# A change to a kernel

A Trainium2 kernel in raw Bass. Each change is traced through the code before it is run; then its result is given, and at the end why.

## The inputs

From the reference program:

~~~python
D_MODEL = 1024
BATCH = 1
SEQ = 512
DEPTH = 1
MIX_A = D_MODEL // 2
MIX_B = D_MODEL - MIX_A
CHUNK = 128
A_GROUPS = 4
A_GROUP_DIM = MIX_A // A_GROUPS
B_HEAD_DIM = 64
B_HEADS = MIX_B // B_HEAD_DIM
LORA_W = 64
LORA_A = 64
LORA_G = 160
RWKV_COLS = 3 * MIX_B + LORA_W + LORA_A + LORA_G
IN_COLS = 2 * MIX_A + RWKV_COLS
FFN_HIDDEN = ((8 * D_MODEL + 3 * 256 - 1) // (3 * 256)) * 256
ALPHA = (2 * DEPTH) ** 0.25
BETA = (8 * DEPTH) ** -0.25
LN_EPS = 1e-5
GN_EPS = 64e-5
D_MIX = D_MODEL
D_NSA = D_MIX // 2
D_CONV = D_MIX - D_NSA
HEAD_DIM = 64
N_HEADS = D_NSA // HEAD_DIM
N_KV = 2
REP = N_HEADS // N_KV
KV_W = N_KV * HEAD_DIM
N_GATES = 3 * N_HEADS
D_IN = D_NSA + 6 * KV_W + N_GATES + 3 * D_CONV
L_CMP = 32
S_CMP = 16
L_SLC = 64
N_SEL = 16
WINDOW = 512
Q_BLOCK = 128
CMP_HIDDEN = 256
CONV_W = 3
D_FF = 2816
N_BUCKETS = 32
MAX_DIST = 128
RMS_EPS = 1e-6
NEG = -1e30
FORCE_BONUS = 1e4
_drawn_inputs = setup_inputs
def setup_inputs(seed=0):
    out = dict(first_inputs(seed))
    for name, value in second_inputs(seed + 1).items():
        if name != "x":
            out[name + "_2"] = value
    return out
def setup_inputs(seed=0):
    import zlib
    import numpy as np
    out = dict(_drawn_inputs(seed))
    spreads = {}
    factors = {'b_ada': 2.867,
     'sg_ln_g': 8.0,
     'sg_ln_b': 38.459,
     'b_s': 4.264,
     'w_up': 7.739,
     'a0': 8.0,
     'k_k': 36.487,
     'k_a': 8.0,
     'lnx_g': 8.0,
     'lnx_b': 40.588,
     'pe_cmp_k_2': 3.769}
    for name, (base, spread) in spreads.items():
        noise = np.random.default_rng([zlib.crc32(name.encode()), seed]).standard_normal(out[name].shape)
        drawn = base * np.exp(spread * noise) if base else spread * noise
        out[name] = jnp.asarray(drawn.astype(out[name].dtype))
    for name, factor in factors.items():
        out[name] = (out[name] * factor).astype(out[name].dtype)
    return out
~~~

## The kernel

This version passes the check below. Parts that the changes do not touch are left out, as marked.

~~~python
import math
import numpy as np
import concourse.bass as bass
from concourse import mybir
F32 = mybir.dt.float32
F32R = mybir.dt.float32r
ACT = mybir.ActivationFunctionType
ALU = mybir.AluOpType
AX_X = mybir.AxisListType.X
P = 128
SEQ = 512
TT = SEQ // P
DM = 1024
KC = DM // P
MIX = 512
# ... lines 16 to 25 left out
N_HEADS, N_KV, REP = 8, 2, 4
L_CMP, S_CMP = 32, 16
N_CMP = (SEQ - L_CMP) // S_CMP + 1
CMP_HID = 256
# ... lines 30 to 45 left out
def shape_constants():
# ... lines 47 to 49 left out
        at, n = CONSTS[name]
# ... lines 51 to 59 left out
    put("ident64", (np.arange(P)[:, None] % HD) == np.arange(HD)[None, :])
    dist = (SEQ - 1) - np.arange(SEQ)
    exact = N_BUCKETS // 2
    d = np.maximum(dist, 0)
    df = np.maximum(d, 1).astype(np.float32)
    scaled = np.log(df / np.float32(exact)) / np.float32(math.log(MAX_DIST / exact))
    large = exact + (scaled * np.float32(N_BUCKETS - exact)).astype(np.int32)
    bucket = np.where(d < exact, d, np.minimum(large, N_BUCKETS - 1))
    c[:N_BUCKETS, CONSTS["onehot"][0]:][:, :SEQ] = bucket[None, :] == np.arange(N_BUCKETS)[:, None]
# ... lines 69 to 72 left out
def weight_units():
    base = 2 * MIX
    lora = base + 3 * MIX
    win = [("lora0", ((lora, 256),)), ("k0", ((base + MIX, 256),)), ("lora1", ((lora + 160, 128),)),
           ("k1", ((base + MIX + 256, 256),))]
    win += [(f"r{j}", ((base + 256 * j, 256),)) for j in range(2)]
# ... lines 79 to 89 stand in the diff
        units += second[:n]
        second = second[n:]
    units += gates[0]
    units += [(f"out1_{n}", "w_out", 2 * n * P, 2, ((0, DM),)) for n in range(4)]
    for m in range(FT):
        units.append((f"up1_{m}", "w_ffn_in", 0, KC, ((m * P, P), (FFN + m * P, P))))
        if m - 1 in GATE_AT:
            units.append(gates[1][GATE_AT.index(m - 1)])
    for n in range(FT // 2):
        units.append((f"down1_{n}", "w_ffn_out", 2 * n * P, 2, ((0, DM),)))
    kv = MIX
    win2 = [("cmp", ((kv, 256),)), ("slc", ((kv + 256, 256),)), ("gates", ((kv + 768, 24),)), ("win", ((kv + 512, 256),))]
# ... lines 102 to 104 left out
    units += [(name, "w_in_2", 0, KC, ranges) for name, ranges in win2]
    units += [(f"out2_{n}", "w_out_2", 2 * ((n + 2) % 4) * P, 2, ((0, DM),)) for n in range(4)]
    units += [(f"up2_{m}", "w_ffn_up_2", 0, KC, ((m * P, P), (FFN + m * P, P))) for m in range(FT)]
    units += [(f"down2_{n}", "w_ffn_down_2", 2 * n * P, 2, ((0, DM),)) for n in range(FT // 2)]
    return units
UNITS = weight_units()
# ... lines 111 to 120 left out
class Order:
    def __init__(self, eng, own):
        self.eng, self.own, self.count, self.last = eng, own, {}, None
    def done(self, ins, sem=None):
        sem = self.own if sem is None else sem
        self.count[sem.name] = self.count.get(sem.name, 0) + 1
        ins.then_inc(sem, 1)
        self.last = (sem, self.count[sem.name])
    def settle(self):
        self.eng.wait_ge(*self.last)
    def step(self, ins, sem=None):
        self.done(ins, sem)
        self.settle()
# ... lines 134 to 140 left out
    def add(self, name, bank=None, dve=0, act=0, unit=None):
        if bank is None:
            bank = self.shared[self.turn % len(self.shared)]
            self.turn += 1
        before = {e: self.drains[e][bank] for e in self.drains}
        if unit is None:
            self.fills[bank] += 1
        self.drains["dve"][bank] += dve
        self.drains["act"][bank] += act
        after = {e: self.drains[e][bank] for e in self.drains}
        by = "filled" if unit is None else "unit_used"
        count = self.fills[bank] if unit is None else SPLIT_AT[UNIT_AT[unit]] + 1
        self.of[name] = (bank, count, before, after, by)
def plan_banks():
    b = Banks()
    turn = [0]
    def dense(name, drains):
        pair = 4 if name in ("up1_0", FIRST_UNITS[0]) else 2 * (turn[0] % 2)
        turn[0] += 1
        for j, drain in enumerate(drains):
            b.add((name, j), pair + j, unit=name if j == len(drains) - 1 else None, **drain)
    def dense_rows(name, last_unit, act=0):
        for t in range(TT):
# ... lines 164 to 170 stand in the diff
        dense(name, drains=[dict(dve=1, act=1)] * (1 if name == "lora1" else 2))
        if name == "k0":
            b.add("bias", act=1)
        for step in EARLY.get(name, ()):
            plan_prep(b, *step)
    for name in ("pv0", "pv1", "pu0", "pu1"):
        dense(name, drains=[dict(act=1)] * 2)
        for step in EARLY.get(name, ()):
# ... lines 179 to 203 left out
        for i, bank in enumerate((pair, pair + 1, 2 - pair, 3 - pair)):
            b.add((stage, 0, i), bank, **drains)
        for i, bank in enumerate((4, 5, 6, 7) if stage == "h4" else (pair, pair + 1, 6, 7)):
# ... lines 207 to 218 left out
    for name, at, drain in (("z", 0, dict(act=1)), ("a", 0, dict(act=1)), ("kk", 6, dict(dve=1)),
                            ("bonus", 13, dict(dve=1)), ("g", 13, dict(act=1))):
# ... lines 221 to 305 left out
BEHIND = 3
# ... lines 307 to 349 left out
def build(nc, src, out):
# ... lines 351 to 354 left out
    def place(name, shape, dt=F32, at=None):
        size = (4 * int(np.prod(shape[1:])) + 31) // 32 * 32
        if at is None:
            at = byte["at"]
            byte["at"] += size
        t = nc.alloc_sbuf_tensor_at(name, list(shape), dt, offset=at)
        return t, at + size
    def sem(name):
        return ctx.enter_context(nc.semaphore(name))
# ... lines 364 to 372 left out
    acc, _ = place("acc", [P, 2 * DM])
# ... lines 374 to 376 left out
    affine, _ = place("affine", [P, 4, KC])
    gate_cols, _ = place("gate_columns", [P, 2, KC])
    modc, _ = place("mod_columns", [P, 2 * KC])
# ... lines 380 to 388 left out
    arena = (byte["at"] + 511) // 512 * 512
    nxt = arena
    def here(name, shape, dt=F32):
        nonlocal nxt
        t, nxt = place(name, shape, dt, nxt)
        return t
# ... lines 395 to 400 stand in the diff
    masks = here("masks", [P, 4 * CH])
    mask_de = here("mask_de", [P, 2, CH])
    ident64 = here("ident64", [P, HD])
    restart = here("restart", [P, SEQ])
# ... lines 405 to 412 stand in the diff
    sg_g = here("sg_g", [P, MIX])
    sg_b = here("sg_b", [P, MIX])
    gm_end = nxt
    pair_at = nxt
    def operand_buffers(p):
        return {"ar": here(f"ar{p}", [P, 2, SEQ]), "bt": here(f"bt{p}", [P, SEQ]), "kt": here(f"kt{p}", [P, SEQ])}
# ... lines 419 to 424 stand in the diff
    row_a, _ = place("row_a", [P, DM], F32, pair_at)
    row_b, _ = place("row_b", [P, DM], F32, pair_at + 4096)
    up, z = place("up", [P, P], F32, pair_at + 8192)
    grow, z = place("grow", [N_HEADS, GRID], F32, z)
    assert z <= pair_at + 12288 <= pair_end
    onehot, z = place("onehot", [P, SEQ], F32, pair_at + 16384)
    relb, _ = place("relb", [P, N_HEADS], F32, z)
    assert pair_end <= nc.sbuf_usable_end, (pair_end, nc.sbuf_usable_end)
    nxt = gm_at
    gts = here("gts", [P, 2, SEQ // CH, HD])
    hs = here("hs", [P, SEQ // CH, 2, HD])
    assert nxt <= gm_end
    nxt = slots_at
    operands += [operand_buffers(p) for p in (2, 3)]
    set_at = slots_at + 2 * 8192
    assert nxt <= set_at
# ... lines 441 to 443 left out
        for name, shape in (("blk", blk_shape), ("nde", [P, 2, 2, TT, CH]), ("vt", [P, TT, P]), ("dur", dur_shape), ("z0", z_shape)):
# ... lines 445 to 453 left out
    nxt = arena
    xn2, _ = place("xn2", [P, TT, DM], F32, nxt)
    w1 = here("w1", [P, L_CMP // 2, CMP_HID])
# ... lines 457 to 465 left out
    strip = here("strip", [P, N_HEADS, SEQ])
# ... lines 467 to 483 left out
    assert nxt <= nc.sbuf_usable_end, nxt
    scores = [acc[:, SEQ * j:SEQ * j + SEQ] for j in range(3)] + [kvc[:, 0, :]]
    raw_hidden = acc[:, 3 * SEQ:3 * SEQ + CMP_HID]
    probsT = [acc[:, 3 * SEQ:4 * SEQ], sc4[:], turned_probs[:, 0, :], turned_probs[:, 1, :]]
    before_turn = {n: acc[:, SEQ * j:SEQ * j + SEQ] for j, n in enumerate(("slc", "win", "gates"))}
    row3, z = place("row3", [P, DM], F32, arena + 4 * TT * DM)
    rms_t, z = place("rms_t", [P, DM], F32, z)
    row4, z = place("row4", [P, DM], F32, act_at)
    diag, _ = place("diag", [P, TT, P], F32, arena + 6 * TT * DM)
    rms_t2, z = place("rms_t2", [P, DM], F32, z)
# ... lines 494 to 498 left out
    drained = {"dve": [sem(f"dve_drained{i}") for i in range(8)],
               "act": [sem(f"act_drained{i}") for i in range(8)]}
    raw_landed = [sem(f"raw_landed{i}") for i in range(RAW)]
# ... lines 502 to 509 stand in the diff
                             "y_hi", "y_lo_first", "y_lo", "y_lo_last", "gates_ready", "var1", "root1", "xn2_ready", "affine2", "hid_hi_ready",
                             "hid_ready", "var2", "root2", "offset_ready", "ss3", "root3", "xn3_ready", "grow_ready", "strip_ready", "blk_ready", "hc_ready", "low_ready",
                             "zeroed", "cmp_scaled", "exp_done", "gate_ready", "o_ready", "upper_free", "y2_hi", "y2_lo", "squares_ready",
# ... lines 513 to 515 left out
    def bank(name):
        return banks[job(name)[0]]
    def claim(pe, name):
        b, _, before, _, _ = job(name)
# ... lines 520 to 525 left out
    def await_full(eng, name):
        eng.wait_ge(*full_sem(name))
    def await_drained(eng, name, by):
        b, _, _, after, _ = job(name)
        eng.wait_ge(drained[by][b], after[by])
    def await_part(eng, name, by, n):
        b, _, before, _, _ = job(name)
# ... lines 533 to 536 left out
        b, _, _, after, _ = job(name)
        return drained[by][b], after[by]
    def drain(name, by):
        return drained[by][job(name)[0]]
    def raw_ready(eng, n):
        eng.wait_ge(raw_landed[n % RAW], 16 * (n // RAW + 1))
    def col(name, j=0):
        return pc[:, COLS[name] + j:COLS[name] + j + 1]
# ... lines 545 to 555 left out
        at, n = CONSTS[name]
# ... lines 557 to 559 left out
    def second_act(act, a, convert, affine_half, square_x, root_x, scaled_x):
        act.wait_ge(load["strip0"], 16)
        act.dma_start(strip[:], bass.AP(scratch.tensor, P - 1, [[GRID - 1, P], [P * GRID, N_HEADS], [1, SEQ]])).then_inc(load["strip"], 16)
        act.dma_start(w2k[:], src["w2k"]).then_inc(load["tabs"], 16)
        act.dma_start(w2v[:], src["w2v"]).then_inc(load["tabs"], 16)
        act.dma_start(w1[:], src["w1"][0]).then_inc(load["w1"], 16)
# ... lines 566 to 569 left out
        def compress_first(kv):
            await_full(act, ("raw_hidden", kv))
            a.done(act.activation(raw_hidden, bank(("raw_hidden", kv))[:, 0:CMP_HID], ACT.Copy), drain(("raw_hidden", kv), "act"))
            if kv == "k":
                act.dma_start(w1[:], src["w1"][1]).then_inc(load["w1"], 16)
# ... lines 575 to 590 left out
        for name in FIRST_UNITS:
# ... lines 592 to 596 left out
            if name in ("cmp", "q0", "q1"):
                for j in range(2):
                    await_full(act, (name, j))
                    if name == "cmp":
                        a.done(act.activation(kvc[:, j, :], bank((name, j))[:], ACT.Copy), drain((name, j), "act"))
                        continue
                    for g in range(N_KV):
                        rows = head_of(g)
                        a.done(act.activation(q2[rows, 2 * int(name[1]) + j + REP * g, :], bank((name, j))[rows, :], ACT.Copy,
                                              scale=-(HD ** -0.5)), drain((name, j), "act"))
            elif name in ("slc", "win"):
                keys = ksl if name == "slc" else kwn
                await_full(act, (name, 0))
                for g in range(N_KV):
                    for half in (g, 1 - g):
                        a.done(act.activation(keys[0][head_of(half), g, :], b0[head_of(g), :], ACT.Copy), drain((name, 0), "act"))
                await_full(act, (name, 1))
                a.done(act.activation(before_turn[name], bank((name, 1))[:], ACT.Copy), drain((name, 1), "act"))
# ... lines 615 to 627 left out
        for n, unit in enumerate(SLOT_UNITS):
            convert()
            for slot in slots_of(n):
                if 0 <= slot - 3 < len(ITEMS):
# ... lines 632 to 641 left out
                    a.done(act.activation(to, bank(("turn2", item))[:, 0:w], ACT.Copy), drain(("turn2", item), "act"))
                if 0 <= slot < len(ITEMS):
# ... lines 644 to 647 left out
                    else:
                        a.step(act.activation(scores[x][:, 0:w], scores[x][:, 0:w], ACT.Exp, bias=low[:, x:x + 1],
                                              scale=-1.0, accum_out=den[:, x:x + 1]), S["exp_done"])
                if slot - 4 in PAIR_END:
                    name = ("values", slot - 4)
                    await_full(act, name)
                    a.done(act.activation(out_hi[:, PAIR_END.index(slot - 4), :], bank(name)[:], ACT.Copy), drain(name, "act"))
            if unit[:2] == "cg":
                for j in range(2):
                    await_full(act, (unit, j))
                    a.done(act.activation(cgT[:, 2 * int(unit[2]) + j, :], bank((unit, j))[:], ACT.Copy), drain((unit, j), "act"))
# ... lines 659 to 662 left out
        act.dma_start(row3[:], src["mix_post"].partition_broadcast(P)).then_inc(load["rows3"], 16)
        def squares_of_rows(stage, e, t, temp):
            first, second = squares[:, 2 * t:2 * t + 1], squares[:, 2 * t + 1:2 * t + 2]
            for j, total in enumerate((first, second)):
                await_full(act, (stage, t, j))
                a.step(act.activation(temp[:, 0:SEQ], bank((stage, t, j))[:], ACT.Square, accum_out=total), drain((stage, t, j), "act"))
# ... lines 669 to 701 left out
        for n in range(FT // 2):
            if n < FT // 2 - 2:
                convert()
            if n == 0:
                await_full(act, (f"up2_{FT - 1}", 1))
                act.dma_start(row4[:], src["ffn_post"].partition_broadcast(P)).then_inc(load["rows4"], 16)
# ... lines 708 to 710 left out
    def second_dve(dve, d, ts, tt, stt, affine_lo_half, inverse_x, low_part, low_quarter):
        V = dve
# ... lines 713 to 755 left out
        dve.wait_ge(load["strip"], 16)
# ... lines 757 to 770 left out
        def scaled(item):
# ... lines 772 to 774 left out
            ts(probs, probs, weights4[:, x:x + 1], gate[:, i, 3 * h + part:3 * h + part + 1], ALU.mult, ALU.mult, sem=S["weight_ready"])
# ... lines 776 to 797 left out
        def head_scores(slot, h, i):
# ... lines 799 to 802 left out
            d.step(V.tensor_tensor_reduce(out=scores[x][:, 0:w], in0=bank(("scores", slot))[:, 0:w],
                                          in1=strip[:, h, at:at + w], scale=1.0, scalar=3e38, op0=ALU.add, op1=ALU.min,
                                          accum_out=low[:, x:x + 1]), drain(("scores", slot), "dve"))
# ... lines 806 to 845 left out
        def add_rms(stage, e, t, row, between=()):
# ... lines 847 to 856 left out
        def last_rows(t):
# ... lines 858 to 861 left out
            for j in range(2):
# ... lines 863 to 866 left out
                else:
                    at = DM * (t % 2) + SEQ * j
                    stt(acc[:, at:at + SEQ], bank(name)[:], rstd[:, t:t + 1], row4[:, h], ALU.mult, ALU.mult, sem=drain(name, "dve"))
        low_part("out2_3")
        dve.wait_ge(load["rows3"], 16)
# ... lines 872 to 892 left out
        dve.wait_ge(load["rows4"], 16)
        for t in range(TT):
            last_rows(t)
    def second_pe(pe, three, next_unit, dense_feature, dense_token, dense_rows, dense_halves, fill):
        def compress_first(kv):
            j = "kv".index(kv)
            pe.wait_ge(load["w1"], 16 * (j + 1))
            pe.wait_ge(load["tabs"], 32)
# ... lines 901 to 1001 left out
        def attention_beside(n):
            slots, first = slots_of(n), 0 if n else BEHIND
# ... lines 1004 to 1026 left out
    def finish(sp):
        for t in range(TT - 1):
            sp.wait_ge(S["added"], 2 * t + 2)
            sp.dma_start(out[0, tok(t), :], xres[:, t, :]).then_inc(load["out"], 16)
        t = TT - 1
        sp.wait_ge(S["added"], 2 * t + 1)
        sp.dma_start(out[0, tok(t), 0:SEQ], xres[:, t, 0:SEQ]).then_inc(load["out"], 16)
        await_drained(sp, ("ff2", t, 1), "dve")
        sp.dma_start(out[0, tok(t), SEQ:DM], xres[:, t, SEQ:DM]).then_inc(load["out"], 16)
        sp.wait_ge(load["out"], 16 * (TT + 1))
    @block.sync
    def _(sp):
        sp.dma_start(pc[:], src["params"]).then_inc(load["params"], 16)
# ... lines 1040 to 1045 stand in the diff
                if m in SPLIT_AT:
                    sp.wait_ge(lo_ready, SPLIT_AT[m] + 1)
                else:
                    sp.wait_ge(ada_used, m + 1 - sum(1 for i in SPLIT_UNITS if i < m))
            sp.dma_start(raw[n % RAW][:, :UNIT_SIZE[n]],
# ... lines 1051 to 1057 stand in the diff
                sp.dma_start(row_b[:], src["emb_ln_b"].partition_broadcast(P)).then_inc(load["rows0"], 16)
            elif UNITS[n][0] == "k1":
                sp.dma_start(wup[:], src["lora_up"]).then_inc(load["masks"], 16)
                sp.dma_start(gup[:], src["g_up_pad"]).then_inc(load["masks"], 16)
                sp.dma_start(masks[:], const("mask_s")).then_inc(load["masks"], 16)
# ... lines 1063 to 1068 stand in the diff
                sp.dma_start(sg_g[:], src["sg_ln_g"].partition_broadcast(P)).then_inc(load["gmlp"], 16)
                sp.dma_start(sg_b[:], src["sg_ln_b"].partition_broadcast(P)).then_inc(load["gmlp"], 16)
        finish(sp)
    def prep_side(o, p, part):
# ... lines 1073 to 1075 left out
        def times(out, x, y, sem=None):
# ... lines 1077 to 1102 left out
    def _(pool):
        o = Order(pool, pool_step)
        def split(units):
            for n in units:
                i, size = SPLIT_AT[n], UNIT_SIZE[n]
                if n in BY_VECTOR:
                    continue
                if i and SPLIT_UNITS[i - 1] in BY_VECTOR:
                    pool.wait_ge(lo_ready, i)
# ... lines 1112 to 1117 stand in the diff
                prep_side(o, *args)
            elif kind == "stage" and args[0] == "s":
                p = args[1]
                d = sets[p % 2]
# ... lines 1122 to 1144 left out
    def _(act):
        a = Order(act, act_step)
        at = [0]
        def convert():
# ... lines 1149 to 1151 left out
            if UNITS[n][0][:6] == "down1_":
                act.wait_ge(S["gated"], int(UNITS[n][0][6:]) + 1)
# ... lines 1154 to 1157 left out
            a.done(act.activation(whi[i % SPLIT][:, :UNIT_SIZE[n]], raw[n % RAW][:, :UNIT_SIZE[n]], ACT.Copy),
                   hi_ready)
        act.wait_ge(load["params"], 16)
        a.done(act.activation(pc[:, COLS["c"]:COLS["c"] + KC], pc[:, COLS["c"]:COLS["c"] + KC], ACT.Silu), S["silu_c"])
        act.wait_ge(S["eps_ready"], 1)
        def vector_row():
            for j in range(2):
                await_full(act, ("c_row", j))
                a.done(act.activation(c_row[:, SEQ * j:SEQ * j + SEQ], bank(("c_row", j))[:], ACT.Copy), drain(("c_row", j), "act"))
        def root_of_variance(t, n):
            act.wait_ge(S["var1"], n + 1)
            a.done(act.activation(rstd[:, t:t + 1], mv[:, t, 1:2], ACT.Sqrt, bias=eps[:, 0:1]), S["root1"])
        def normalise(n, t, sem):
# ... lines 1171 to 1177 stand in the diff
                   drain(("h1", k), "act"))
            a.done(act.activation(act_hi[:, k, :], full, ACT.Copy), drain(("h1", k), "act"))
        root_of_variance(0, 0)
        root_of_variance(1, 1)
        normalise(0, 0, S["xn_ready"])
        root_of_variance(2, 2)
        normalise(0, 1, S["xn_ready"])
        convert()
        root_of_variance(3, 3)
        normalise(0, 2, S["xn_ready"])
        vector_row()
        normalise(0, 3, S["xn_ready"])
# ... lines 1190 to 1193 left out
        def unshifted(name, j, dest, mu):
            await_full(act, (name, j))
            a.done(act.activation(dest, bank((name, j))[:], ACT.Copy, scale=omu[:, mu:mu + 1]), drain((name, j), "act"))
        def prep_act(p, part):
# ... lines 1198 to 1200 left out
            if part == 0:
                if p == 0:
                    act.wait_ge(S["rows_free"], 1)
                elif p == 1:
                    act.wait_ge(load["once"], 16)
# ... lines 1206 to 1228 left out
            elif part == 13:
                await_full(act, ("g", p))
                a.done(act.activation(kT[:, p, :], bank(("g", p))[:], ACT.Copy), drain(("g", p), "act"))
        def bias_rows():
            await_full(act, "bias")
            a.step(act.activation(grow[:, 0:SEQ], bank("bias")[0:N_HEADS, :], ACT.Copy, scale=-1.0), drain("bias", "act"))
            act.wait_ge(S["future_ready"], 1)
            act.dma_start(rows_once, grow[:]).then_inc(load["once"], 16)
        def spread_rows():
            act.wait_ge(load["once"], 16)
            act.dma_start(scratch, rows_once.unsqueeze(1).to_broadcast([N_HEADS, P, GRID])).then_inc(load["strip0"], 16)
        for name, previous in zip(W_IN1, ("", *W_IN1)):
# ... lines 1241 to 1244 left out
            if name in ("lora0", "lora1"):
# ... lines 1246 to 1248 left out
                if name == "lora1":
                    convert()
                    act.wait_ge(S["shift_ready"], 3)
# ... lines 1252 to 1276 left out
        def chunk_act(stage, p):
            d = sets[p % 2]
            def copy(o, name, i):
                a.done(act.activation(o, i, ACT.Copy), drain(name, "act"))
# ... lines 1281 to 1315 left out
        def norm_act(p, part):
# ... lines 1317 to 1323 left out
            elif part == 6:
                await_full(act, ("yt", p))
                a.done(act.activation(turned_y[q][:], bank(("yt", p))[:], ACT.Identity, bias=col("lnx_b", p),
                                      scale=col("lnx_g", p)), drain(("yt", p), "act"))
# ... lines 1328 to 1355 left out
        act.dma_start(row_a[:], src["ln1_g"].partition_broadcast(P)).then_inc(load["rows1"], 16)
        act.dma_start(row_b[:], src["ln1_b"].partition_broadcast(P)).then_inc(load["rows1"], 16)
# ... lines 1358 to 1375 left out
        act.wait_ge(S["affine1"], 1)
# ... lines 1377 to 1386 left out
        def ffn_first(m):
# ... lines 1388 to 1390 left out
            a.done(act.activation(acc[:, 0:SEQ], bank((name, 0))[:], ACT.Silu), drain((name, 0), "act"))
# ... lines 1392 to 1400 left out
        for n in range(FT // 2 - 2):
            convert()
            if n == 2:
                act.wait_ge(unit_used, SPLIT_AT[UNIT_AT["down1_2"]] + 1)
                act.dma_start(row2_a[:], src["ln2_g"].partition_broadcast(P)).then_inc(load["rows2"], 16)
                act.dma_start(row2_b[:], src["ln2_b"].partition_broadcast(P)).then_inc(load["rows2"], 16)
        def square_x(e, t):
            if e == 0 and t >= 2:
                act.wait_ge(S["row2_ready"], 2 * (t - 1))
# ... lines 1410 to 1412 left out
        def rows_stats(t):
            if t == 1:
                act.wait_ge(S["summed"], 2)
# ... lines 1416 to 1443 left out
    def _(dve):
        d = Order(dve, dve_step)
        V = dve
        def ts(out, in0, s1, s2=None, op0=ALU.mult, op1=None, sem=None):
            d.step(V.tensor_scalar(out, in0, s1, s2, op0, op1) if op1 is not None else
                   V.tensor_scalar(out, in0, s1, None, op0), sem)
        def tt(out, a, b, op, sem=None):
            d.step(V.tensor_tensor(out, a, b, op), sem)
        def stt(out, a, s, b, op0, op1, sem=None):
            d.step(V.scalar_tensor_tensor(out=out, in0=a, scalar=s, in1=b, op0=op0, op1=op1), sem)
# ... lines 1454 to 1473 left out
        def offset(t):
            stt(mv[:, t, 0:1], mv[:, t, 0:1], -1.0, rstd[:, t:t + 1], ALU.mult, ALU.mult, sem=S["offset_ready"])
# ... lines 1476 to 1479 left out
        def affine_row(t, g, b, sem=None):
            tt(xres[:, t, :], xres[:, t, :], g[:], ALU.mult)
            tt(xres[:, t, :], xres[:, t, :], b[:], ALU.add, sem)
        def ada_sums(name, starts, sums):
            n = UNIT_AT[name]
            raw_ready(dve, n)
            for j, (start, total) in enumerate(zip(starts, sums)):
                w = raw[n % RAW][:, DM * j:DM * j + DM]
# ... lines 1488 to 1497 stand in the diff
        def second_column(k):
            scale = modc[:, KC + k:KC + k + 1]
            ada_sums(f"ada1_{k}", (col("b_sh2", k), modc[:, k:k + 1]), (affine[:, 3, k:k + 1], scale))
            ts(affine[:, 2, k:k + 1], scale, col("ln1_g", k))
            stt(affine[:, 3, k:k + 1], scale, col("ln1_b", k), affine[:, 3, k:k + 1], ALU.mult, ALU.add,
                sem=S["affine1"] if k == KC - 1 else None)
        def gate_sums(g, n):
            b = ("b_gt1", "b_gt2")[g]
            ada_sums(f"ada{2 + g}_{n}", [col(b, 2 * n + j) for j in range(2)], [gate_cols[:, g, 2 * n + j:2 * n + j + 1] for j in range(2)])
            d.step(V.tensor_copy(stats[:, 0, 0:1], stats[:, 0, 0:1]), S["gate_sums"])
        d.step(V.memset(grow[:, SEQ:], -NEG), S["future_ready"])
        for n, value in enumerate((LN_EPS, RMS_EPS, 1.0)):
            d.step(V.memset(eps[:, n:n + 1], value), S["eps_ready"] if n == 2 else None)
# ... lines 1511 to 1514 left out
        ts(omu[:], pc[:, COLS["mu_l"]:COLS["mu_l"] + N_MU], -1.0, 1.0, ALU.mult, ALU.add)
        ts(modc[:, 0:KC], pc[:, COLS["b_sc1"]:COLS["b_sc1"] + KC], 1.0, op0=ALU.add)
        ts(oka[:], pc[:, COLS["k_a"]:COLS["k_a"] + 4], -1.0, 1.0, ALU.mult, ALU.add)
        for t in range(TT):
            dve.wait_ge(load[f"x{t}"], 16)
            layer_stats(t, xres[:, t, :])
            if t:
# ... lines 1522 to 1528 stand in the diff
            affine_lo(k - 1)
            if k == 2:
                low_part("k0")
        affine_lo(KC - 1)
        ts(modc[:, 0:KC], pc[:, COLS["b_sc2"]:COLS["b_sc2"] + KC], 1.0, op0=ALU.add)
        def shifted(name, j, dest, mu, sem=None):
            await_drained(dve, (name, j), "act")
            stt(dest[:, 1:SEQ], bank((name, j))[:, 0:SEQ - 1], pc[:, COLS["mu_l"] + mu:COLS["mu_l"] + mu + 1],
                dest[:, 1:SEQ], ALU.mult, ALU.add, sem=drain((name, j), "dve"))
        def prep_dve(p, part):
# ... lines 1539 to 1545 left out
            elif part == 6:
                await_full(dve, ("kk", p))
                ts(sq, bank(("kk", p))[:], 1e-24, op0=ALU.max, sem=drain(("kk", p), "dve"))
# ... lines 1549 to 1554 left out
        def pv_stats():
# ... lines 1556 to 1559 left out
            ts(rstd[:], mv[:, :, 1], LN_EPS, op0=ALU.add, sem=S["pv_std"])
# ... lines 1561 to 1569 left out
                    d.step(V.tensor_copy(stats[:, 0, 0:1], stats[:, 0, 0:1]), S["shift_ready"])
# ... lines 1571 to 1603 left out
        def add(name, o, x, y):
            d.done(V.tensor_tensor(o, x, y, ALU.add), drain(name, "dve"))
# ... lines 1606 to 1663 left out
        def norm_dve(p, part):
# ... lines 1665 to 1677 left out
            elif part == 3:
                dve.wait_ge(S["y_sq"], p + 1)
                d.step(V.tensor_reduce(out=y_var[q][:], in_=squares_y[q][:].rearrange("p (b n) -> p b n", n=HD), op=ALU.add, axis=AX_X))
                ts(y_var[q][:], y_var[q][:], 1.0 / HD, GN_EPS, ALU.mult, ALU.add, sem=S["y_var"])
# ... lines 1682 to 1709 left out
        def residual(stage, t, gate, keep=False, between=()):
# ... lines 1711 to 1717 left out
            for j, h in enumerate(halves):
# ... lines 1719 to 1721 left out
                else:
                    stt(xres[:, t, h], xres[:, t, h], ALPHA, b, ALU.mult, ALU.add, sem=drain((stage, t, j), "dve"))
                d.step(V.bn_stats(stats[:, j, :], b if keep else xres[:, t, h]))
            d.step(V.bn_aggr(mv[:, t, :], stats[:]), S["var1"])
        def scaled_rows(t, sem=None):
            for j in range(2):
                name, h = ("ff1", t, j), slice(SEQ * j, SEQ * j + SEQ)
                await_full(dve, name)
                stt(xres[:, t, h], xres[:, t, h], ALPHA, bank(name)[:], ALU.mult, ALU.add, sem=sem or drain(name, "dve"))
# ... lines 1731 to 1736 left out
        def affine_lo_half(stage, half, part):
            for k in range(KC):
# ... lines 1739 to 1741 left out
                if isinstance(part, str):
                    stt(lo, of, col(part, k), hi, ALU.mult, ALU.subtract, sem=drain(name, "dve"))
# ... lines 1744 to 1763 left out
        def gated_unit(n):
# ... lines 1765 to 1767 left out
            tt(rows, rows, acc[:, DM:2 * DM].unsqueeze(1).to_broadcast([P, 2, DM]), ALU.mult, sem=S["gated"])
        for m in range(FT):
# ... lines 1770 to 1772 left out
            tt(acc[:, SEQ:2 * SEQ], bank((name, 1))[:], acc[:, 0:SEQ], ALU.mult, sem=drain((name, 1), "dve"))
            dve.wait_ge(S["hid_hi_ready"], m + 1)
            tt(hid_lo[:, m, :], acc[:, SEQ:2 * SEQ], hid_hi[:, m, :].bitcast(F32), ALU.subtract, sem=S["hid_ready"])
# ... lines 1776 to 1787 left out
        def second_norm(t, between=()):
# ... lines 1789 to 1796 left out
            for j, h in enumerate(halves):
                stt(xres[:, t, h], of[j], rstd[:, t:t + 1], row2_b[:, h], ALU.mult, ALU.add,
                    sem=drain(("ff1", t, j), "dve") if kept else S["row2_ready"])
# ... lines 1800 to 1815 left out
    def _(pe):
# ... lines 1817 to 1859 left out
        def rows_product(stage, n, n_units, weights, parts, t, k, turned=False, banks_of=range(2)):
# ... lines 1861 to 1869 left out
        def dense_rows(stage, unit, n_units, parts, begun=None, ready=None, turned=False, turn=None):
# ... lines 1871 to 1956 left out
        def turn_x(features, wait=False):
            for k in features:
                claim(pe, ("h1", k))
            for t in range(TT):
                if wait:
                    pe.wait_ge(S["xn_ready"], t + 1)
# ... lines 1963 to 1966 left out
        def first_products(name, weights, k):
            (hi, lo), w = weights
            if k == 0:
                for j in range(2):
                    claim(pe, (name, j))
            await_drained(pe, ("h1", k), "dve")
            for j in range(2):
                c = slice(P * j, P * j + P)
                mm = three(bank((name, j))[:], (hi[:, k, c], lo[:, k, c]), (act_hi[:, k, :], act_lo[:, k, :]), k == 0, k == KC - 1)
                if k == KC - 1:
                    mm.then_inc(full_sem((name, j))[0], 1)
# ... lines 1978 to 1981 left out
        pe.wait_ge(S["silu_c"], 1)
        pe.wait_ge(load["ident"], 16)
        for j in range(2):
            claim(pe, ("c_row", j))
            across(("c_row", j), lambda i: col("c", 4 * j + i), 4)
        turn_x((0, 1), wait=True)
        pe.wait_ge(load["consts"], 16)
        lora0 = next_unit("lora0")
        for b in range(KC - 1):
            first_products("lora0", lora0, b)
            if b + 2 < KC:
# ... lines 1993 to 2002 stand in the diff
        fill("bias", pe.matmul(bank("bias")[0:N_HEADS, :], relb[0:N_BUCKETS, :], onehot[0:N_BUCKETS, :], start=True, stop=True))
        def prep_pe(p, part):
            c = slice(P * p, P * p + P)
# ... lines 2006 to 2021 left out
        for name in W_IN1[2:]:
# ... lines 2023 to 2026 left out
            if name == "r0":
                pe.wait_ge(load["masks"], 16 * 5)
                pe.wait_ge(S["lora_ready"], 2)
# ... lines 2030 to 2216 left out
        def mod_rows(j):
            claim(pe, ("mod_rows", j))
            pe.wait_ge(S["gate_sums"], KC // 2)
# ... lines 2220 to 2249 left out
        for m in range(2, FT):
            dense_feature(f"up1_{m}", 2)
            if m == GATE_ROWS_AT:
                pe.wait_ge(S["gate_sums"], KC)
# ... lines 2254 to 2260 left out
def lay_out(inputs):
    x = {k: np.asarray(v) for k, v in inputs.items()}
    c = lambda v: np.asarray(v).reshape(-1, P).T
# ... lines 2264 to 2267 left out
    b = x["b_ada"][0].reshape(6, DM)
    cols = {"c": c(x["c"]), "emb_g": c(x["emb_ln_g"]), "emb_b": c(x["emb_ln_b"]), "mu_l": c(mu[lora:lora + 128]),
# ... lines 2270 to 2273 left out
            "pe_k": np.tile(x["pe_cmp_k_2"][0].T, (2, 1)), "pe_v": np.tile(x["pe_cmp_v_2"][0].T, (2, 1)),
            "has_key": (np.arange(P)[:, None] >= L_CMP - 1).astype(np.float32),
            "b_sh1": c(b[0]), "b_sc1": c(b[1]), "b_sh2": c(b[3]), "b_sc2": c(b[4]), "b_gt1": c(b[2]), "b_gt2": c(b[5])}
# ... lines 2277 to 2289 stand in the diff
    g_up[:, 0] = x["g_up"][0][:P]
    g_up[P - 32:, 1] = x["g_up"][0][P:]
    return {
        "x": x["x"], "params": params, "weights": np.concatenate(parts, 1), "consts": shape_constants(),
        "w_s_t": x["w_s"][0].transpose(2, 0, 1), "b_s": x["b_s"][0], "sg_ln_g": x["sg_ln_g"][0], "sg_ln_b": x["sg_ln_b"][0],
        "emb_ln_g": x["emb_ln_g"], "emb_ln_b": x["emb_ln_b"], "ln1_g": x["ln1_g"][0], "ln1_b": x["ln1_b"][0],
        "ln2_g": x["ln2_g"][0], "ln2_b": x["ln2_b"][0], "lora_up": np.concatenate([x["w_up"][0], x["a_up"][0]], 0),
        "w1": np.stack([x[f"w_cmp_{n}1_2"][0].reshape(L_CMP // 2, P, CMP_HID).transpose(1, 0, 2) for n in "kv"]),
# ... lines 2298 to 2304 stand in the diff
    from concourse.bass_utils import run_bass_kernel_spmd
    nc = bacc.Bacc("TRN2", target_bir_lowering=False, num_devices=1)
    arrays = {f"in_{n}": np.ascontiguousarray(a) for n, a in lay_out(inputs).items()}
    src = {n[3:]: nc.dram_tensor(n, a.shape, mybir.dt.from_np(a.dtype), kind="ExternalInput").ap()
           for n, a in arrays.items()}
    out = nc.dram_tensor("out", (1, SEQ, DM), F32, kind="ExternalOutput").ap()
    build(nc, src, out)
    return run_bass_kernel_spmd(nc, [arrays], core_ids=[0]).results[0]["out"]
~~~

## The check

Each version is built for the chip and then run in the instruction-level simulator with its race detector on. The run must end, and the outputs must be finite and agree with the reference within bounds. A version can fail by a data race, a semaphore race, a deadlock, NaN or inf, wrong values, a read of memory that it has not written, or a refusal by the build. The simulator fills memory that was never written with NaN and refuses most reads of bytes that still belong to an earlier tile. The race detector takes semaphore waits and drains, with what follows from them, as order. Queue order serves between TensorE's matmuls and transposes, except in the row-tile case below; on another engine it does not order a compute instruction's write after an earlier compute instruction's read, whatever the distance. It also counts as data races, when nothing orders them, two engines on one PSUM bank and 32-partition quadrant, reads included; two matmuls from different row tiles of one tiling mode into one bank and quadrant; and two Pool instructions in which different Q7 cores both read or both write the same 16 partitions, the cores being counted from each operand's start partition. A wait on an engine's compute instruction covers its earlier compute instructions. Most reads of SBUF or PSUM bytes last written under another tensor's name are refused, padding included.

## Change 1, to the kernel above

~~~diff
--- before.py
+++ after.py
@@ -79,11 +79,10 @@
     win += [(f"v{j}", ((base + 2 * MIX + 256 * j, 256),)) for j in range(2)]
     win += [(f"pv{j}", ((MIX + 256 * j, 256),)) for j in range(2)]
     win += [(f"pu{j}", ((256 * j, 256),)) for j in range(2)]
-    first = [(f"ada0_{k}", "w_ada", 0, KC, ((k * P, P), (DM + k * P, P))) for k in range(KC)]
     second = [(f"ada1_{k}", "w_ada", 0, KC, ((3 * DM + k * P, P), (4 * DM + k * P, P))) for k in range(KC)]
     gates = [[(f"ada{g}_{n}", "w_ada", 0, KC, ((at + 2 * n * P, 2 * P),)) for n in range(KC // 2)] for g, at in ((2, 2 * DM), (3, 5 * DM))]
     win = [(name, "w_in", 0, KC, ranges) for name, ranges in win]
-    units = win[:1] + first[:2] + win[1:2] + first[2:]
+    units = win[:2]
     for unit in win[2:]:
         units.append(unit)
         n = ADA_BEHIND.get(unit[0], 0)
@@ -164,7 +163,7 @@
             for j in range(2):
                 b.add((name, t, j), 2 * t + j, dve=1, act=act, unit=last_unit if (t, j) == (TT - 1, 1) else None)
     for j in range(2):
-        b.add(("c_row", j), 6 + j, act=1)
+        b.add(("c_row", j), 6 + j, act=1, dve=1)
     for k in range(KC):
         b.add(("h1", k), 4 + k % 2, dve=1, act=2)
     for name in W_IN1[:8]:
@@ -395,6 +394,7 @@
     kT, rT, vT = (here(f"{n}T", [P, PAIRS, SEQ]) for n in "krv")
     lora = here("lora", [P, SEQ])
     gd = here("gd", [P, 2, SEQ])
+    u_at = nxt
     uT = here("uT", [P, 4, SEQ])
     wup = here("wup", [P, MIX])
     gup = here("gup", [P, 2, MIX])
@@ -405,8 +405,10 @@
     zero_state = here("zero_state", [P, HD])
     pend = [here(f"chunk_decay{i}", [P, SEQ // CH]) for i in range(PAIRS)]
     y_mean, y_var = ([here(f"{n}{q}", [P, 2 * TT]) for q in range(2)] for n in ("y_mean", "y_var"))
+    ys_at = nxt
     ys = [here(f"y{q}", [P, TT, 2, HD]) for q in range(2)]
     gm_at = nxt
+    assert gm_at - ys_at == 4 * DM
     pv = here("pv", [P, TT, MIX])
     wsT = here("wsT", [P, 4, P])
     bs = here("bs", [P, 4, P])
@@ -419,6 +421,10 @@
     operands = [operand_buffers(p) for p in range(2)]
     work = {n: here(n, [P, SEQ]) for n in ("cs", "kk", "sq")}
     pair_end = nxt
+    early = [place(f"first_piece{k}", [P, 2, DM], F32, at)[0]
+             for k, at in enumerate((pair_at, gm_at + 8192, arena + 8192, arena + 16384, u_at, gm_at, arena))]
+    early = [[x[:, j, :] for j in range(2)] for x in early]
+    early.append([acc[:, 0:DM], place("first_piece7", [P, DM], F32, gm_at - 4096)[0][:]])
     rps = [operands[q]["ar"][:, 0, :] for q in range(2)]
     c_row = acc[:, DM:2 * DM]
     squares_y, turned_y = ([operands[q][n] for q in range(2)] for n in ("kt", "bt"))
@@ -502,8 +508,8 @@
     hi_ready, lo_ready, unit_used, ada_used = sem("hi_ready"), sem("lo_ready"), sem("unit_used"), sem("ada_used")
     act_step, dve_step, pool_step = sem("act_step"), sem("dve_step"), sem("pool_step")
     load = {n: sem(f"load_{n}") for n in ("ident", "x0", "x1", "x2", "x3", "params", "consts", "masks", "gmlp", "rows0", "rows1", "rows2",
-                                          "out", "rel", "tabs", "w1", "once", "strip0", "strip", "rows3", "rows4")}
-    S = {n: sem(n) for n in ("summed", "gated", "row2_ready", "eps_ready", "silu_c", "column_ready", "gate_sums", "future_ready", "xn_ready", "affine1", "shift_ready", "lora_ready",
+                                          "out", "rel", "tabs", "w1", "once", *(f"first{k}" for k in range(KC)), "strip0", "strip", "rows3", "rows4")}
+    S = {n: sem(n) for n in ("summed", "gated", "row2_ready", "eps_ready", "silu_c", "column_ready", "shift_rows", "shift_summed", "gate_sums", "future_ready", "xn_ready", "affine1", "shift_ready", "lora_ready",
                              "kk_raw", "kk_sq", "cs_ready", "exp_ready", "minus_ready", "r_ready", "ep_ready", "rows_free", "root_ready", "inverse_ready", "norm_root", "prep_ready",
                              "operands_ready", "u_ready", "wst_ready", "pv_ready", "pv_std", "pv_root", "gelu_ready",
                              "r0_ready", "zero_ready", "y_centred", "y_sq", "y_var", "y_norm", "yb_ready",
@@ -1040,6 +1046,10 @@
         for t in range(TT):
             sp.dma_start(xres[:, t, :], src["x"][0, tok(t), :]).then_inc(load[f"x{t}"], 16)
         sp.dma_start(ident[:], const("ident")).then_inc(load["ident"], 16)
+        def first_pieces(pieces):
+            for k in pieces:
+                for j in range(2):
+                    sp.dma_start(early[k][j], src["first_ada"][:, 2 * DM * k + DM * j:2 * DM * k + DM * j + DM]).then_inc(load[f"first{k}"], 16)
         for n in range(len(UNITS)):
             if n >= RAW:
                 m = n - RAW
@@ -1051,7 +1061,11 @@
                          src["weights"][:, UNIT_START[n]:UNIT_START[n + 1]]).then_inc(raw_landed[n % RAW], 16)
             if n == 0:
                 sp.dma_start(bd64[:], const("bd64")).then_inc(load["consts"], 16)
-            elif UNITS[n][0] == "ada0_7":
+                first_pieces(range(3))
+            elif UNITS[n][0] == "k0":
+                first_pieces(range(3, KC))
+                sp.wait_ge(S["column_ready"], 1)
+                sp.wait_ge(S["shift_summed"], 1)
                 sp.dma_start(relb[0:N_BUCKETS, :], src["rel_bias_t"]).then_inc(load["rel"], 16)
                 sp.dma_start(onehot[0:N_BUCKETS, :], const("onehot")[0:N_BUCKETS]).then_inc(load["rel"], 16)
                 sp.dma_start(row_a[:], src["emb_ln_g"].partition_broadcast(P)).then_inc(load["rows0"], 16)
@@ -1063,6 +1077,8 @@
                 sp.dma_start(mask_de[:], const("mask_de").rearrange("p (a b) -> p a b", a=2)).then_inc(load["masks"], 16)
                 sp.dma_start(ident64[:], const("ident64")).then_inc(load["masks"], 16)
             elif UNITS[n][0] == "r0":
+                sp.wait_ge(S["column_ready"], 2)
+                sp.wait_ge(S["shift_summed"], 2)
                 sp.dma_start(up[:], const("up")).then_inc(load["gmlp"], 16)
                 sp.dma_start(wsT[:], src["w_s_t"]).then_inc(load["gmlp"], 16)
                 sp.dma_start(bs[:], src["b_s"].partition_broadcast(P)).then_inc(load["gmlp"], 16)
@@ -1112,6 +1128,10 @@
                 pool.wait_ge(hi_ready, i + 1)
                 pool.tensor_tensor(wlo[i % SPLIT][:, :size], raw[n % RAW][:, :size], whi[i % SPLIT][:, :size],
                                    ALU.subtract).then_inc(lo_ready, 1)
+        await_drained(pool, ("c_row", 1), "act")
+        for k in range(KC):
+            pool.wait_ge(load[f"first{k}"], 32)
+            o.done(pool.tensor_tensor(early[k][0], early[k][0], c_row, ALU.mult), S["shift_rows"])
         split(SPLIT_UNITS[:len(W_IN1)])
         for kind, *args in CHUNK_SCHEDULE:
             if kind == "prep":
@@ -1171,7 +1191,11 @@
             act.wait_ge(S["offset_ready"], TT * n + t + 1)
             a.done(act.activation(xres[:, t, :], xres[:, t, :], ACT.Identity, bias=mv[:, t, 0:1], scale=rstd[:, t:t + 1]), sem)
         def affine_hi(k):
+            act.wait_ge(S["shift_rows"], k + 1)
+            a.done(act.activation(early[k][0], early[k][0], ACT.Copy, accum_out=affine[:, 3, k:k + 1]), S["shift_summed"])
+            act.wait_ge(S["shift_summed"], k + 1)
             act.wait_ge(S["column_ready"], k + 1)
+            a.step(act.activation(affine[:, 1, k:k + 1], affine[:, 1, k:k + 1], ACT.Identity, bias=affine[:, 3, k:k + 1]))
             await_full(act, ("h1", k))
             full = bank(("h1", k))[:]
             a.step(act.activation(full, full, ACT.Identity, bias=affine[:, 1, k:k + 1], scale=affine[:, 0, k:k + 1]),
@@ -1488,10 +1512,17 @@
                 d.step(V.tensor_tensor_reduce(out=w, in0=w, in1=c_row, scale=1.0, scalar=start, op0=ALU.mult, op1=ALU.add,
                                               accum_out=total), ada_used if j else None)
         def mod_column(k):
-            scale = modc[:, KC + k:KC + k + 1]
-            ada_sums(f"ada0_{k}", (col("b_sh1", k), modc[:, k:k + 1]), (affine[:, 1, k:k + 1], scale))
+            scale, start = modc[:, KC + k:KC + k + 1], modc[:, k:k + 1]
+            dve.wait_ge(load[f"first{k}"], 32)
+            for j in range(2):
+                if k == 0:
+                    await_drained(dve, ("c_row", j), "act")
+                w = early[k][1][:, SEQ * j:SEQ * j + SEQ]
+                d.step(V.tensor_tensor_reduce(out=w, in0=w, in1=bank(("c_row", j))[:], scale=1.0, scalar=scale if j else start,
+                                              op0=ALU.mult, op1=ALU.add, accum_out=scale),
+                       drain(("c_row", j), "dve") if k == KC - 1 else None)
             ts(affine[:, 0, k:k + 1], scale, col("emb_g", k))
-            stt(affine[:, 1, k:k + 1], scale, col("emb_b", k), affine[:, 1, k:k + 1], ALU.mult, ALU.add, sem=S["column_ready"])
+            ts(affine[:, 1, k:k + 1], scale, col("emb_b", k), col("b_sh1", k), ALU.mult, ALU.add, sem=S["column_ready"])
         def affine_lo(k):
             await_drained(dve, ("h1", k), "act")
             tt(act_lo[:, k, :], bank(("h1", k))[:], act_hi[:, k, :].bitcast(F32), ALU.subtract, sem=drain(("h1", k), "dve"))
@@ -1522,7 +1553,6 @@
                 scale_and_offset(t - 1)
         scale_and_offset(TT - 1)
         low_part("lora0")
-        await_drained(dve, ("c_row", 1), "act")
         mod_column(0)
         for k in range(1, KC):
             mod_column(k)
@@ -1993,10 +2023,10 @@
                 turn_x((b + 2,))
             if b == 3:
                 k0 = next_unit("k0")
-            if b >= 3:
-                first_products("k0", k0, b - 3)
+            for k in {3: (0,), 4: (1, 2), 5: (3, 4), 6: (5,)}.get(b, ()):
+                first_products("k0", k0, k)
         first_products("lora0", lora0, KC - 1)
-        for k in range(KC - 4, KC):
+        for k in range(KC - 2, KC):
             first_products("k0", k0, k)
         pe.wait_ge(load["rel"], 32)
         claim(pe, "bias")
@@ -2277,13 +2307,15 @@
     for n in ("w0", "a0", "k_k", "k_a", "r_k", "lnx_g", "lnx_b"):
         cols[n] = c(x[n])
     params = np.concatenate([cols[n] for n in COLS], 1)
+    by_feature = lambda w: w.T.reshape(2, P, DM).swapaxes(0, 1).reshape(P, 2 * DM)
+    ada = x["w_ada"][0]
+    first_ada = np.concatenate([by_feature(np.concatenate([ada[:, at + k * P:at + k * P + P] for at in (0, DM)], 1)) for k in range(KC)], 1)
     parts = []
     for _, matrix, row, tiles, ranges in UNITS:
         w = x[matrix][0]
         w = np.concatenate([w[row:row + tiles * P, a:a + n] for a, n in ranges], 1)
         if matrix == "w_ada":
-            w = w.T.reshape(2, P, DM).swapaxes(0, 1).reshape(P, 2 * DM)
-            parts.append(w)
+            parts.append(by_feature(w))
             continue
         parts.append(w.reshape(tiles, P, -1).transpose(1, 0, 2).reshape(P, -1))
     g_up = np.zeros((P, 2, MIX), np.float32)
@@ -2298,7 +2330,7 @@
         "w2k": np.tile(x["w_cmp_k2_2"][0].reshape(2, P, HD).transpose(1, 0, 2), (1, 1, 2)),
         "w2v": x["w_cmp_v2_2"][0].reshape(2, P, HD).transpose(1, 0, 2), "rel_bias_t": x["rel_bias_2"].T,
         "mix_post": x["norm_mix_post_2"][0], "ffn_post": x["norm_ffn_post_2"][0],
-        "g_up_pad": g_up,
+        "g_up_pad": g_up, "first_ada": first_ada,
     }
 def kernel(**inputs):
     import concourse.bacc as bacc
~~~

### Trace

1. Hunks in order.
- `weight_units` drops the eight `ada0_k` units. `units = win[:2]` makes lora0 n=0 and k0 n=1.
- `plan_banks` gives c_row (banks 6, 7) `dve=1`.
- `u_at`, `ys_at` and an assert are added. `early` places seven [P,2,DM] tensors of 8192 bytes. Piece 7 is `acc[:, 0:DM]` plus 4096 bytes at `gm_at - 4096`.
- Semaphores first0..first7, shift_rows and shift_summed are added.
- SP loads the pieces around n=0 and n=1 and gains two pairs of waits.
- Pool multiplies `early[k][0]` by c_row. ACT sums it and adds the sum to `affine[:,1,k]`.
- DVE's `mod_column` reduces only the scale row against PSUM. Its single c_row wait moves inside `mod_column`.
- PE spreads the k0 products differently. The host adds `first_ada`.

2. Which bytes lie under each piece? kT, rT and vT are 8192 bytes each, at arena, arena+8192 and arena+16384: pieces 6, 2 and 3. uT is 4·512·4 = 8192: piece 4 ends exactly at wup. pv is 8192: piece 5. wsT, bs, sg_g and sg_b are 2048 each, filling gm_at+8192 to gm_at+16384: piece 1 ends at pair_at. Piece 0 covers pair_at to +8192, which is row_a and row_b. `up` starts at +8192, grow follows it, and onehot starts at +16384, so the early memset of `grow[:, SEQ:]` is clear of it. ys is 2·2048 = 4096, matching the new assert, so masks, restart and zero_state stay below piece 7. No piece overlaps another, and pair_end does not grow.

3. Can a load overwrite piece 0 in use? SP waits `column_ready >= 1` and `shift_summed >= 1` before row_a and row_b. The first comes from the last DVE `ts` of `mod_column(0)`, after both settled reductions. The second comes from ACT's Copy, itself behind `shift_rows >= 1` from Pool. All three users are covered. Piece 1 has the same pair at 2 before wsT through sg_b at r0. The k1 loads go to wup, gup, masks and similar, outside every piece.

4. Can projections overwrite pieces 2 to 7 in use? A k0 result is full only after its product 7, which awaits DVE's drain of h1 7, and that follows ACT's drains of h1 7. Before those, ACT waited shift_rows 8, shift_summed 8 and column_ready 8. A writer behind k0's full signal is therefore ordered after Pool, ACT and DVE on every piece. lora0's result has the same dependence. Early memsets in lines 1511 to 1514 and any early use of `acc[:, 0:DM]` are left out. Apart from piece 7 itself, the visible early DVE and ACT code uses only c_row's half of acc.

5. Do counts and data arrival agree? Each piece has two DMAs of 16 on its own semaphore, and both Pool and DVE wait 32. That is the full value, as the Trainium skill's "DMA: Bandwidth & Descriptors" requires. Pool increments shift_rows 1..8, ACT increments shift_summed 1..8, and DVE increments column_ready 1..8. Each has one producer engine.

6. Is c_row ready for both readers? Pool waits for bank 7's ACT drain, whose second copy follows the first, and that wait covers ACT's earlier instruction. DVE at k=0 waits each bank's ACT drain before reading it, so PE's write and ACT's read of that bank are finished. Later trips only read. At k=7, j=0 increments DVE's drain for bank 6 and j=1 for bank 7, one each, matching `dve=1`. h1 uses banks 4 and 5. lora0 and k0 get pairs 0 and 2 unless they are FIRST_UNITS[0], whose name belongs to the second block. The next claim on 6 or 7 consults the new drain count; the claim body is left out, but `before` now carries it.

7. Are the operands legal? DVE's reduction has one SBUF and one PSUM tensor, within the skill page "PSUM — Partial Sum Buffer", which allows one PSUM tensor input on VectorE. The scalar is a [P,1] SBUF column. For j=1 scalar and accum_out are both `scale`: the start value is read and the total written later, and j=0 was settled. Pool's three operands are all SBUF fp32, from partition 0, so each Q7 core keeps its own partitions. Consecutive k touch different outputs. ACT's Copy with accum_out is in place over 1024 elements. The next ACT instruction reads that total as bias after `wait_ge(S["shift_summed"], k + 1)`. The Identity is a `step`, so `full` sees the finished offset.

8. Are the values the same? `by_feature` on 256 columns gives row 0 = shift and row 1 = scale for block k. Scale starts at `modc[:,k]` = 1+b_sc1 and adds halves 0..511 and 512..1023, with banks 0 and 1 of c_row matching by j. Offset is scale·emb_b + b_sh1, then plus the shift sum. That equals the former expression. `affine[:,3,k]` is temporary; `second_column` overwrites it after affine_lo(7), which followed ACT's drains.

9. Does anything wait in a ring? SP issues lora0, pieces 0 to 2, k0 and pieces 3 to 7 before its first new wait. Pool's eight trips need only these and c_row, so none depends on lora1. DVE computes the low parts of lora0 and k0, at the start and at k==2, so Pool's later split start does not hold them. column_ready 1 needs DVE alone; shift_summed 1 needs ACT to reach affine_hi(0). Would ACT convert lora1 earlier? Lines 1190 to 1193 and 1241 to 1244 are left out, but formerly lora1 lay after ada0_7 and its slot depended on consumed ada columns. The visible convert calls before that point include only one, and the visible lora1 branch is later. The trip at r0 asks for column 2 and sum 2, both reached without r0.

10. Are removed waits and counts consistent? `ada_used` lost the increments of ada0 along with those units, and SP's formula counts only the remaining non-split units. The first `ada1` unit is now the first increment. Hidden code depending on the absolute parity of raw slots cannot be checked.

11. PE products: b=3 gives k0's 0; b=4 gives 1, 2; b=5 gives 3, 4; b=6 gives 5; the tail gives 6, 7. All eight occur once, start at 0, stop at 7, and each trails its lora0 partner, so `act_lo` is present. k0's low part is made after affine_lo(1), while PE asks for it at b=3, after lora0 product 2. DVE's next stages need h1 2, turned already at b=0. No ring forms.

12. No fault was found in the printed lines. The riskiest new access is the row_a load over piece 0, closed by `sp.wait_ge(S["shift_summed"], 1)` with the column_ready wait. Residual doubt lies in a hidden early user of acc or of the arena, the raw slot mapping, and the ACT convert order. The forecast is a pass.

Verdict before the run: it passes the check (chance of passing: 80 in 100).

### Result

The version passed the check. It also gave the right result on a Trainium2 chip.

## Why change 1 passed

A near version failed with a data race:

~~~text
PsumBankConflict: PSUM bank conflict (core 0): DVE READ(bank6) and the earlier Activation READ(bank6) both use PSUM bank 6, partitions 0-31, and nothing orders them: the earlier instruction is Activation instruction #10 and engine DVE is only synchronized with Activation instructions through #8.
Prior Instruction I-789 : ACT Activation wait:S[filled6]>=1 out=[dt.float32@acc_59_set+1024:[[2048, 128], [1, 512]]] in=[dt.float32@bank6_set:[[512, 128], [1, 512]], 0, 1, 0] func=ActivationFunctionType.Copy  update:S[act_drained6]++1
[cut]
~~~

From that version to this one:

~~~diff
--- before.py
+++ after.py
@@ -1517,5 +1517,5 @@
             for j in range(2):
                 if k == 0:
-                    await_full(dve, ("c_row", j))
+                    await_drained(dve, ("c_row", j), "act")
                 w = early[k][1][:, SEQ * j:SEQ * j + SEQ]
                 d.step(V.tensor_tensor_reduce(out=w, in0=w, in1=bank(("c_row", j))[:], scale=1.0, scalar=scale if j else start,
~~~

The change makes DVE read `bank(("c_row", j))` in PSUM, where `mod_column` formerly read the SBUF copy `c_row`. ACT's `vector_row` reads those same banks, 6 and 7. Two engines may not touch one PSUM bank and quadrant unordered, reads included. That rule is in the check's text and the message, and the Trainium skill's "PSUM — Partial Sum Buffer" says the same for silicon.

The line that keeps it right is `await_drained(dve, ("c_row", j), "act")` at `k == 0`. Each half waits for its own bank's ACT drain; later trips follow on the same queue after settled steps, with no further ACT read of this fill. The near version had `await_full(dve, ("c_row", j))`, which only shows that PE filled the bank. The message shows both sides of this: the ACT Copy I-789 waits `S[filled6]>=1` and raises `act_drained6`, while DVE is synchronized only through Activation #8 and the Copy is #10. Both readers then start from the same fill.

The deleted `await_drained(dve, ("c_row", 1), "act")` had stood before `mod_column(0)`; its job is now done inside the loop. `dve=1` in `plan_banks`, with one drain increment per bank at `k == KC - 1`, records the new reader for the next claim. Dropping that count is not run.

The trace in hindsight. The forecast was right. Step 6 decided it: DVE waits for each bank's ACT drain, and the drain counts match. Step 12 ranked the row_a load as riskiest; the near run broke at step 6's place.

Step 11 is false in "PE asks for it at b=3, after lora0 product 2": the loop issues lora0 product 3 before `next_unit("k0")`. Its conclusion survives, since DVE runs `low_part("k0")` at k==2, before affine_lo(3).

Step 9 is false in "column_ready 1 needs DVE alone": `mod_column(0)` also waits for SP's loads on `load["first0"]` and for ACT's drains of both c_row banks, which PE fills. Its conclusion survives, since SP issues piece 0 before its first new wait, and no printed line makes the c_row work depend on a load behind that wait.

Steps 4, 6, 8, 9 and 10 lean on left-out lines: early users of acc, the claim body, where `second_column` is called, the ACT convert order and the slot mapping. The pass settles those doubts for the simulator, and the chip run gave the right result.

To carry over. When a change makes a second engine read a PSUM bank directly instead of its SBUF copy, check that it waits for the first reader's drain and not only for the fill, and that its own drain is counted for the bank's next claim.
